# A change to a kernel

A Trainium2 kernel in Tile. Each change is traced through the code before it is run; then its result is given, and at the end why.

## The inputs

From the reference program:

~~~python
D_MODEL = 1024
BATCH = 1
SEQ = 256
DEPTH = 1
GLA_HEADS = 4
GLA_DK = 64
GLA_DV = 128
GLA_LOWRANK = 16
GLA_TAU = 16.0
GLA_CHUNK = 64
MOBA_HEADS = 8
MOBA_DH = 64
MOBA_BLOCK = 256
MOBA_TOPK = 3
MOBA_QCHUNK = 128
REL_BUCKETS = 32
REL_MAX_DIST = 128
MEM_LEN = 256
MEM_HEADS = 4
MEM_DH = 128
N_GROUPS = 4
EXPERTS_PER_GROUP = 8
N_EXPERTS = N_GROUPS * EXPERTS_PER_GROUP
TOPK_IN_GROUP = 2
D_EXPERT = 512
MOE_BLOCK = 128
EPS = 1e-6
GLA_QK = GLA_HEADS * GLA_DK
GLA_V = GLA_HEADS * GLA_DV
MOBA_W = MOBA_HEADS * MOBA_DH
MEM_W = MEM_HEADS * MEM_DH
IN_SPLITS = (GLA_QK, GLA_QK, GLA_V, GLA_V, GLA_LOWRANK, MOBA_W, MOBA_W, MOBA_W, D_MODEL, D_MODEL)
D_IN = sum(IN_SPLITS)
SPLIT_POINTS = tuple(sum(IN_SPLITS[:i + 1]) for i in range(len(IN_SPLITS) - 1))
DEPTH_2 = 2
DIFF_HEADS = 4
DIFF_HEAD_DIM = 64
DIFF_WIDTH = DIFF_HEADS * 2 * DIFF_HEAD_DIM
SB_HEADS = 8
SB_HEAD_DIM = 64
SB_WIDTH = SB_HEADS * SB_HEAD_DIM
IN_COLS = 3 * DIFF_WIDTH + 3 * SB_WIDTH + 2 * D_MODEL
def setup_inputs(seed=0):
    out = dict(first_inputs(seed))
    for name, value in second_inputs(seed + 1).items():
        if name != "x":
            out[name + "_2"] = value
    return out
def setup_inputs(seed=0):
    import zlib
    import numpy as np
    out = dict(_drawn_inputs(seed))
    spreads = {}
    factors = {'g_mem': 4.167,
     'g_cross': 3.888,
     'b_gate_2': 8.0,
     'diff_subln_2': 4.814,
     'norm_ffn_2': 3.074,
     'norm_final_2': 8.043,
     'g_moe': 3.242,
     'b_router_group': 8.0,
     'b_router_expert': 3.523}
    for name, (base, spread) in spreads.items():
        noise = np.random.default_rng([zlib.crc32(name.encode()), seed]).standard_normal(out[name].shape)
        drawn = base * np.exp(spread * noise) if base else spread * noise
        out[name] = __import__('jax').numpy.asarray(drawn.astype(out[name].dtype))
    for name, factor in factors.items():
        out[name] = (out[name] * factor).astype(out[name].dtype)
    return out
~~~

## The kernel

This version passes the check below. Parts that the changes do not touch are left out, as marked.

~~~python
import collections
import itertools
import math
from contextlib import ExitStack
import numpy as np
import concourse.bass as bass
import concourse.tile as tile
from concourse import mybir
from concourse._compat import with_exitstack
F32 = mybir.dt.float32
F32R = mybir.dt.float32r
I32 = mybir.dt.int32
AF = mybir.ActivationFunctionType
ALU = mybir.AluOpType
AX = mybir.AxisListType
P = 128
T = 256
NT = T // P
D = 1024
KD = D // P
KC = 2
RAW = 4
MOE_RAW = 9
LAG = 3
EPS = 1e-6
NEG = -1e30
BUCKET_FROM = [16, 19, 21, 24, 27, 31, 35, 40, 46, 52, 59, 67, 77, 87, 99, 113]
def _bucket(d):
    return d if d < 16 else 16 + sum(d >= b for b in BUCKET_FROM) - 1
def make_consts():
    i = np.arange(P)
    s, c = i[:, None], i[None, :]
    f = np.float32
    cols = {}
# ... lines 35 to 38 left out
    cols["ones"] = np.ones((P, P), f)
    cols["before"] = (s < c).astype(f)
    cols["kltq"] = (s < c).astype(f)
    cneg = np.where(c <= s, 0.0, NEG).astype(f)
# ... lines 43 to 47 left out
    cols["down_from"] = np.broadcast_to(64 - np.arange(32, dtype=f), (P, 32))
    cols["order"] = np.broadcast_to(np.arange(32, dtype=f), (P, 32))
    oh = np.zeros((P, 384), f)
    for j in range(384):
        if j <= 255:
            oh[_bucket(255 - j), j] = 1.0
        else:
            oh[32, j] = NEG
    cols["bucket"] = oh
# ... lines 57 to 63 left out
    where, at = {}, 0
# ... lines 65 to 69 left out
CONSTS, WHERE = make_consts()
@with_exitstack
def forward(ctx: ExitStack, tc: tile.TileContext, a: dict, out: bass.AP, dbg=None, upto=99):
    nc = tc.nc
    mm = nc.tensor.matmul
    const = ctx.enter_context(tc.tile_pool(name="const", bufs=1))
    big = ctx.enter_context(tc.tile_pool(name="big", bufs=1))
    wraw = ctx.enter_context(tc.tile_pool(name="wraw", bufs=RAW))
    whi = ctx.enter_context(tc.tile_pool(name="whi", bufs=4))
    wlo = ctx.enter_context(tc.tile_pool(name="wlo", bufs=4))
    tmp = ctx.enter_context(tc.tile_pool(name="tmp", bufs=2))
    gbp = ctx.enter_context(tc.tile_pool(name="gbp", bufs=1))
    sml = ctx.enter_context(tc.tile_pool(name="sml", bufs=3))
    psm = ctx.enter_context(tc.tile_pool(name="psm", bufs=4, space=bass.MemoryType.PSUM))
    pst = ctx.enter_context(tc.tile_pool(name="pst", bufs=2, space=bass.MemoryType.PSUM))
    psa = ctx.enter_context(tc.tile_pool(name="psa", bufs=2, space=bass.MemoryType.PSUM))
    dram = ctx.enter_context(tc.tile_pool(name="dram", bufs=1, space=bass.MemoryType.DRAM))
    def new(pool, shape, dt=F32, name="t", **kw):
        return pool.tile(shape, dt, name=name, tag=name, **kw)
    def bcast_rows(ap, n=P):
        return bass.AP(tensor=ap.tensor, offset=ap.offset, ap=[[0, n]] + [list(x) for x in ap.ap])
    x = new(big, [P, NT, D], name="x")
    ctab = new(const, [P, CONSTS.shape[1]], name="ctab")
    first = WHERE["tri16"][0] + P
    nc.scalar.dma_start(out=ctab[:, 0:first], in_=a["consts"][:, 0:first])
    for t in range(NT):
        nc.sync.dma_start(out=x[:, t], in_=a["x"][0, t * P:(t + 1) * P, :])
    def cst(name):
        at, n = WHERE[name]
        return ctab[:, at:at + n]
# ... lines 100 to 102 left out
    def rstd_of(ss, n, dim, name):
        v = new(sml, [P, 8], name="v_" + name)
        nc.vector.tensor_scalar(v[:, :n], ss, 1.0 / dim, EPS, op0=ALU.mult, op1=ALU.add)
        r = new(sml, [P, 8], name="r_" + name)
        nc.gpsimd.tensor_tensor(r[:, :n], v[:, :n], mhalf[:, :n], op=ALU.pow)
        return r
    def gain(ap, pool=gbp, eng=nc.sync):
        g = new(pool, [P, D], name="gain")
        eng.dma_start(out=g, in_=bcast_rows(ap))
        return g
    def split(pool, shape, name):
        return new(pool, shape, F32R, name=name + "h"), new(pool, shape, F32R, name=name + "l")
    def transpose_split(src, hi, lo, t, nk, scale=None):
        ps = new(pst, [P, 4, P], name="tp")
        for k in range(nk):
            nc.tensor.transpose(ps[:, k, :], src[:, k * P:(k + 1) * P], ident)
        h, l = hi[:, :, t * P:(t + 1) * P], lo[:, :, t * P:(t + 1) * P]
        if scale is None:
            nc.scalar.activation(h, ps[:, :nk], AF.Copy)
            nc.vector.tensor_sub(l, ps[:, :nk], h.bitcast(F32))
        else:
            nc.scalar.activation(h, ps[:, :nk], AF.Copy, scale=scale)
            nc.vector.scalar_tensor_tensor(l, ps[:, :nk], scale, h.bitcast(F32), op0=ALU.mult, op1=ALU.subtract)
    def new_h(pool=big, pre="h"):
        return [split(pool, [P, 4, T], pre + n) for n in "AB"]
    def slices(*halves):
        return [(h[0][:, k], h[1][:, k]) for h in halves for k in range(h[0].shape[1])]
    class Norm:
        def __init__(self, g, pool=big, pre="h"):
            self.g, self.h = g, new_h(pool, pre)
            self.ss = new(sml, [P, 2, NT], name="ss" + pre)
        def feed(self, src, t, half):
            hs = slice(half * 512, half * 512 + 512)
            xg = new(tmp, [P, 512], name="xg")
            nc.vector.tensor_mul(xg, src, self.g[:, hs])
            transpose_split(xg, *self.h[half], t, 4)
            sq = new(tmp, [P, 512], name="sq", bufs=1)
            nc.scalar.activation(sq, src, AF.Square, accum_out=self.ss[:, half, t:t + 1])
        def done(self):
            s2 = new(sml, [P, NT], name="s2")
            nc.vector.tensor_add(s2, self.ss[:, 0], self.ss[:, 1])
            self.r = rstd_of(s2, NT, D, "n")
            self.xs = slices(*self.h)
            return self
        def scale(self, t):
            return self.r[:, t:t + 1]
    def norm_rows(src, g, out):
        ss = new(sml, [P, 1], name="ss")
        nc.scalar.activation(out, src, AF.Square, accum_out=ss)
        r = rstd_of(ss, 1, D, "n")
        nc.vector.scalar_tensor_tensor(out, src, r[:, 0:1], g, op0=ALU.mult, op1=ALU.mult)
    def scaled(dst, src, r, eng):
        if eng == "s":
            nc.scalar.activation(dst, src, AF.Copy, scale=r)
        else:
            nc.vector.tensor_scalar(dst, src, r, None, op0=ALU.mult)
    PIN = "avp"
    def keep(ins, on=True):
        if on:
            tc.keep_in_program_order(ins)
        return ins
    def wload(parts, kc, n, raws=None):
        pool, tag = next(raws) if raws else (wraw, "raw")
        def view(v):
            return v if n == 512 else v.rearrange("p k n -> p (k n)")[:, 0:kc * n].rearrange("p (k n) -> p k n", n=n)
        raw = view(new(pool, [P, KC, 512], name=tag))
        at = 0
        for src in parts:
            w = src.shape[1]
            nc.sync.dma_start(out=raw[:, :kc, at:at + w], in_=src.rearrange("(k p) n -> p k n", p=P))
            at += w
        h = view(new(whi, [P, KC, 512], F32R, name="wh"))
        l = view(new(wlo, [P, KC, 512], F32R, name="wl"))
        keep(nc.scalar.activation(h[:, :kc], raw[:, :kc], AF.Copy), raws)
        keep(nc.vector.tensor_sub(l[:, :kc], raw[:, :kc], h[:, :kc].bitcast(F32)), raws and "v" in PIN)
        return h, l
    def dense(xs, parts, n, evac, tail=1):
        nk = len(xs)
        ps = [new(psm, [P, 512], name="mm") for _ in range(NT)]
        step = KC if n == 512 else nk
        chunks = [(k0, min(step, nk - k0)) for k0 in range(0, nk, step)]
        def go(t, k0, kc, wh, wl):
            for i, (part, ww) in enumerate(((0, wh), (1, wh), (0, wl))):
                for k in range(kc):
                    mm(ps[t][:, :n], xs[k0 + k][part][:, t * P:(t + 1) * P], ww[:, k, :n],
                       start=(k0 == 0 and i == 0 and k == 0), stop=(k0 + kc == nk and i == 2 and k == kc - 1))
        held = []
        for c, (k0, kc) in enumerate(chunks):
            ww = wload([p[k0 * P:(k0 + kc) * P, :] for p in parts], kc, n)
            if c < len(chunks) - tail:
                for t in range(NT):
                    go(t, k0, kc, *ww)
            else:
                held.append((k0, kc, *ww))
        for t in range(NT):
            for c in held:
                go(t, *c)
            evac(t, ps[t])
    def add_to_x(xs, W, then=None):
        for half in range(2):
            hs = slice(half * 512, (half + 1) * 512)
            def evac(t, ps):
                nc.vector.tensor_add(x[:, t, hs], x[:, t, hs], ps)
                if then:
                    then(x[:, t, hs], t, half)
            dense(xs, [W[:, hs]], 512, evac, tail=3 if half else 1)
    def dump(name, ap):
        if dbg is not None and name in dbg:
            nc.sync.dma_start(out=dbg[name], in_=ap)
    gmix = gain(a["g_mix"][0], eng=nc.gpsimd)
    nc.scalar.preload_act_table_set("natural_log_exp_and_others")
    n1 = Norm(gmix)
    for t in range(NT):
        for half in range(2):
# ... lines 217 to 224 left out
    mp = mix.enter_context(tc.tile_pool(name="mixp", bufs=1))
    wah, wa_l = wload([w_in[:, 1536:1536 + P]], KD, P)
    pt = new(psa, [P, 512], name="at")
    for i, (part, ww) in enumerate(((0, wah), (1, wah), (0, wa_l))):
        for k in range(KD):
            mm(pt[:, 0:T], ww[:, k], n1.xs[k][part], start=(i == 0 and k == 0), stop=(i == 2 and k == KD - 1))
    alT = new(mp, [16, T], name="alT")
    nc.vector.tensor_copy(alT, pt[0:16, 0:T])
    pl = new(psa, [P, NT, 256], name="at")
    la = new(mp, [P, NT, 256], name="la")
    for t in range(NT):
        mm(pl[:, t], alT[:, t * P:(t + 1) * P], wal, start=True, stop=True)
        nc.vector.scalar_tensor_tensor(la[:, t], pl[:, t], n1.scale(t), bal, op0=ALU.mult, op1=ALU.add)
    az = new(tmp, [P, 512], name="th").rearrange("p (t n) -> p t n", t=NT)
    nc.scalar.activation(az, la, AF.Abs)
    nc.scalar.activation(az, az, AF.Exp, scale=-1.0)
    nc.scalar.activation(az, az, AF.Ln, bias=1.0)
    nc.vector.scalar_tensor_tensor(la, la, 0.0, az, op0=ALU.min, op1=ALU.subtract)
    pbt = new(psa, [P, 2, T], name="at")
    for j in range(2):
        for t in range(NT):
# ... lines 246 to 254 left out
    nc.scalar.activation(d1, d1, AF.Exp, scale=-1.0)
    nc.scalar.activation(d2, d2, AF.Exp, scale=-1.0)
# ... lines 257 to 260 left out
    def evac(t, pp):
        qk = new(tmp, [P, 512], name="rows")
        scaled(qk, pp, n1.scale(t), "s")
        ps = new(pst, [P, 4, P], name="tp")
        for k in range(4):
            nc.tensor.transpose(ps[:, k, :], qk[:, k * P:(k + 1) * P], ident)
        ts = slice(t * P, (t + 1) * P)
        nc.vector.scalar_tensor_tensor(qe[:, :, ts], ps[:, 0:2], 0.125, qe[:, :, ts], op0=ALU.mult, op1=ALU.mult)
        nc.vector.tensor_mul(ke[:, :, ts], ke[:, :, ts], ps[:, 2:4])
        nc.vector.scalar_tensor_tensor(qi[:, :, ts], ps[:, 0:2], 0.125, qi[:, :, ts], op0=ALU.mult, op1=ALU.mult)
        nc.vector.tensor_mul(kd[:, :, ts], kd[:, :, ts], ps[:, 2:4])
# ... lines 272 to 280 left out
    bdram = dram.tile([8, 384], F32, name="bdram")
    nc.gpsimd.dma_start(out=bdram, in_=brow)
    rdram = dram.tile([P, 8 * 384], F32, name="rdram")
# ... lines 284 to 309 left out
    def rows_into(dst, nrm):
        return lambda t, ps: scaled(dst[:, t], ps, nrm.scale(t), "sv"[t])
# ... lines 312 to 316 left out
        rows = slice(c2 * 64, (c2 + 1) * 64)
# ... lines 318 to 332 left out
    def rows_T(dst, nrm, scale=1.0):
        def evac(t, pp):
            qm = new(tmp, [P, 512], name="rows")
            scaled(qm, pp, nrm.scale(t), "vs"[t])
            ps = new(pst, [P, 4, P], name="tp")
            for k in range(4):
                nc.tensor.transpose(ps[:, k, :], qm[:, k * P:(k + 1) * P], ident)
            nc.scalar.activation(dst[:, :, t * P:(t + 1) * P], ps, AF.Copy, scale=scale)
        return evac
# ... lines 342 to 367 left out
    for half in range(2):
        for t in range(NT):
            nmem.feed(mem[:, t, half * 512:half * 512 + 512], t, half)
    nmem.done()
    def softmax_scores(h, ps, qT, kT, rows, j):
        mm(ps[:, 0:256], qT[rows, j, P:2 * P], kT[rows, j, 0:256], start=True, stop=True)
        mm(ps[:, 256:384], qT[rows, j, 0:P], kT[rows, j, 0:P], start=True, stop=True)
# ... lines 375 to 377 left out
        rows = slice((h % 2) * 64, (h % 2) * 64 + 64)
# ... lines 379 to 385 left out
    def transpose_probs(p, name):
        ps = new(pst, [P, 512], name="tp")
        for b in range(3):
            nc.tensor.transpose(ps[:, b * P:(b + 1) * P], p[:, b * P:(b + 1) * P], ident)
        pT = new(tmp, [P, 3, P], name=name)
        nc.any.tensor_copy(pT, ps[:, 0:384].rearrange("p (b q) -> p b q", b=3))
        return pT
# ... lines 393 to 407 left out
    kTc = new(big, [P, 4, T], name="kTc")
    vc = new(big, [P, NT, 512], name="vc")
# ... lines 410 to 415 left out
    def gates(nrm, zg, W, base, bias=None):
        for i in range(4):
            def evac(t, ps):
                dst = zg[:, i // 2, t, (i % 2) * 512:(i % 2) * 512 + 512]
                if bias is None:
                    scaled(dst, ps, nrm.scale(t), "s")
                else:
                    nc.vector.scalar_tensor_tensor(dst, ps, nrm.scale(t), bias[:, i * 512:(i + 1) * 512], op0=ALU.mult, op1=ALU.add)
            dense(nrm.xs, [W[:, base + 512 * i:base + 512 * (i + 1)]], 512, evac)
    def gate_tanh(zg):
        for i in range(2):
            nc.scalar.activation(zg[:, i], zg[:, i], AF.Tanh, scale=0.5)
    def merge(pool, zg, o1, o2, names, W1, W2, Wout, then):
        for half in range(2):
            hs = slice(half * 512, (half + 1) * 512)
            def evac(t, ps):
                nc.vector.scalar_tensor_tensor(zg[:, 0, t, hs], zg[:, 0, t, hs], 1.0, ps, op0=ALU.add, op1=ALU.mult)
            dense(slices(o1), [W1[:, hs]], 512, evac)
        halves = []
        for half in range(2):
# ... lines 436 to 438 left out
            def evac(t, ps):
                nc.vector.scalar_tensor_tensor(zg[:, 1, t, hs], zg[:, 1, t, hs], 1.0, ps, op0=ALU.add, op1=ALU.mult)
                nc.vector.tensor_add(zg[:, 0, t, hs], zg[:, 0, t, hs], zg[:, 1, t, hs])
                transpose_split(zg[:, 0, t, hs], *m, t, 4, scale=0.5)
# ... lines 443 to 459 left out
    rowp = rawstack.enter_context(tc.tile_pool(name="rowp", bufs=1, reuse_waits="tile"))
    moeraw = rawstack.enter_context(tc.tile_pool(name="moeraw", bufs=MOE_RAW, reuse_waits="tile"))
    def finish():
        for t in range(NT):
            nc.sync.dma_start(out=out[0, t * P:(t + 1) * P, :], in_=x[:, t])
    if upto <= 1:
        return finish()
    with tc.tile_pool(name="crossp", bufs=1, reuse_waits="tile") as cp:
# ... lines 468 to 502 left out
        hTf = [new(big, [P, 4, T], F32R, name=n).bitcast(F32) for n in ("hAh", "hBh")]
        def feed_moe(src, t, half):
            hs = slice(half * 512, half * 512 + 512)
            nc.vector.tensor_mul(xgm[:, t, hs], src, gmoe[:, hs])
            ps = new(pst, [P, 4, P], name="tp")
            for k in range(4):
                nc.tensor.transpose(ps[:, k, :], xgm[:, t, half * 512 + k * P:half * 512 + (k + 1) * P], ident)
            nc.scalar.copy(hTf[half][:, :, t * P:(t + 1) * P], ps)
            sq = new(tmp, [P, 512], name="sq", bufs=1)
            nc.scalar.activation(sq, src, AF.Square, accum_out=ssm[:, half, t:t + 1])
# ... lines 513 to 522 left out
        rm = rstd_of(ss, NT, D, "m")
# ... lines 524 to 537 left out
    mp = moe.enter_context(tc.tile_pool(name="moep", bufs=1, reuse_waits="tile"))
    mp2 = moe.enter_context(tc.tile_pool(name="moep2", bufs=1, reuse_waits="tile"))
    raws = itertools.cycle([(wraw, "raw")] * RAW + [(moeraw, "raw")] * MOE_RAW
                           + [(big, n) for n in ("kTc", "vc", "hBl", "hAl")] + [(gbp, "gain")]
                           + [(big, n) for n in ("hAh", "hBh")])
    def s3(name, n):
        return new(mp, [P, NT, n], name=name)
    def b3(v, n):
        return v.to_broadcast([P, NT, n])
    counting = new(rowp, [P, 2, P], F32R, name="counting")
    before, ones = counting[:, 0], counting[:, 1]
    nc.gpsimd.tensor_copy(before, cst("before"))
    nc.gpsimd.tensor_copy(ones, cst("ones"))
    def each(v):
        return v.rearrange("p t (g o) -> p t g o", o=1).to_broadcast([P, NT, 4, 8])
    def by_group(v):
        return v.rearrange("p t (g e) -> p t g e", g=4)
    tt, stt = nc.vector.tensor_tensor, nc.vector.scalar_tensor_tensor
    order, down_from = cst("order"), cst("down_from")
    def first_max(v, n, name, op=ALU.is_equal):
        m, at, mi, oh = s3("m" + name, 1), s3("at" + name, n), s3("mi" + name, 1), s3("oh" + name, n)
        nc.vector.tensor_reduce(m, v, axis=AX.X, op=ALU.max)
        for t in range(NT):
            stt(at[:, t], v[:, t], m[:, t], down_from[:, 0:n], op0=ALU.is_equal, op1=ALU.mult)
        nc.vector.tensor_reduce(mi, at, axis=AX.X, op=ALU.max)
        tt(oh, at, b3(mi, n), op=op)
        return m, oh
    gm, others = first_max(lg[:, :, 0:4], 4, "g", ALU.not_equal)
    em = s3("em", 32)
    stt(by_group(em), each(others), NEG, by_group(lg[:, :, 4:36]), op0=ALU.mult, op1=ALU.add)
    m1, oh1 = first_max(em, 32, "a")
    em2 = s3("em2", 32)
    stt(em2, oh1, -3e38, em, op0=ALU.mult, op1=ALU.add)
    m2, oh2 = first_max(em2, 32, "b")
    am = new(mp, [P, NT, 32], F32R, name="am")
    tt(am, oh1, oh2, op=ALU.add)
    pk = new(psa, [P, NT, 32], name="at")
    mm(pk[:, 0], before, am[:, 0], start=True, stop=True)
    mm(pk[:, 1], before, am[:, 1], start=True, stop=False)
    mm(pk[:, 1], ones, am[:, 0], start=False, stop=True)
    key = s3("key", 32)
    stt(key, am.bitcast(F32), -1000.0, pk, op0=ALU.mult, op1=ALU.add)
    xs2 = [new(mp, [P, KD, 3, 2, 32], F32R, name="xs%d" % i) for i in range(2)]
    hs2 = [new(mp, [P, 4, 3, 2, 32], F32R, name="hs%d" % i) for i in range(2)]
    for v in xs2 + hs2:
        nc.gpsimd.memset(v[:, :, 1].bitcast(F32), 0.0)
    comb = cst("comb")
    slots = cst("slots")
    wg, wu, wd = a["w_exp_gate"][0], a["w_exp_up"][0], a["w_exp_down"][0]
    sels, Yg, sT = {}, {}, {}
    UNITS = [(1 + 2 * u, 2 + 2 * u) for u in range(15)] + [(31,)]
    agenda, clock = collections.defaultdict(list), [0]
    def at(n, fn, *args):
        if n <= 0:
            fn(*args)
        else:
            agenda[clock[0] + n].append((fn, args))
    def tick():
        clock[0] += 1
        for fn, args in agenda.pop(clock[0], ()):
            fn(*args)
    def flush():
        while agenda:
            tick()
    def gather(u, first, step, lag):
        n = sum(len(v) for v in UNITS[u:u + 2])
        e0 = UNITS[u][0]
        sel = sels[u] = new(mp2, [P, NT, 4, 32], F32R, name="sel")
        if n < 4:
            nc.gpsimd.memset(sel[:, :, n:].bitcast(F32), 0.0)
        tt(sel[:, :, 0:n], key[:, :, e0:e0 + n].rearrange("p t (e o) -> p t e o", o=1).to_broadcast([P, NT, n, 32]),
           slots[:, None, None, :].to_broadcast([P, NT, n, 32]), op=ALU.is_equal)
        def piece(k0):
            ps = new(pst, [P, 2, 2, 2, 2, 32], name="tp")
            for k in range(2):
                for half in range(2):
                    for t in range(NT):
                        mm(ps[:, k, :, :, half].rearrange("p u e r -> p (u e) r"), hr[half][:, t, (k0 + k) * P:(k0 + k + 1) * P],
                           sel[:, t], start=(t == 0), stop=(t == NT - 1))
            at(lag, read, k0, ps)
        def read(k0, ps):
            for i in range(2):
                keep(nc.scalar.copy(xs2[i][:, k0:k0 + 2, 0::2].rearrange("p k e d r -> p k e (d r)"),
                               ps[:, :, i].rearrange("p k e d r -> p k e (d r)")))
        for i in range(4):
            at(first + step * i, piece, 2 * i)
    gather(0, 0, 0, 0)
    h0 = new(mp, [P, NT, 512], name="Y", bufs=2)
    hT0 = new(mp, [P, 4, T], name="Y", bufs=2)
    def expert0(acc, lhs, W, nk):
        for k0 in range(0, nk, KC):
            pool, tag = next(raws)
            raw = new(pool, [P, KC, 512], name=tag)
            nc.sync.dma_start(out=raw, in_=W[k0 * P:(k0 + KC) * P, :].rearrange("(k p) n -> p k n", p=P))
            for t in range(NT):
                for k in range(KC):
                    mm(acc[t], lhs(k0 + k, t), raw[:, k], start=(k0 + k == 0), stop=(k0 + k == nk - 1))
                yield
    def rows0(k, t):
        return hTf[k // 4][:, k % 4, t * P:(t + 1) * P]
    def run(side):
        for _ in side:
            pass
    g0 = [new(psm, [P, 512], name="mm") for _ in range(NT)]
    run(expert0(g0, rows0, wg[0], KD))
    for t in range(NT):
        nc.scalar.activation(h0[:, t], g0[t], AF.Sigmoid, scale=rm[:, t:t + 1])
        stt(h0[:, t], g0[t], rm[:, t:t + 1], h0[:, t], op0=ALU.mult, op1=ALU.mult)
    def up0():
        u0 = [new(psa, [P, 512], name="at") for _ in range(NT)]
        yield from expert0(u0, rows0, wu[0], KD)
        for t in range(NT):
            stt(h0[:, t], u0[t], rm[:, t:t + 1], h0[:, t], op0=ALU.mult, op1=ALU.mult)
            ps = new(pst, [P, 4, P], name="tp")
            for k in range(4):
                nc.tensor.transpose(ps[:, k, :], h0[:, t, k * P:(k + 1) * P], ident)
            nc.scalar.copy(hT0[:, :, t * P:(t + 1) * P], ps)
    def down0():
        for half in range(2):
            hs = slice(half * 512, (half + 1) * 512)
            py = [new(psa, [P, 512], name="at") for _ in range(NT)]
            yield from expert0(py, lambda k, t: hT0[:, k, t * P:(t + 1) * P], wd[0, :, hs], 4)
            for t in range(NT):
                stt(x[:, t, hs], py[t], wt[:, t, 0:1], x[:, t, hs], op0=ALU.mult, op1=ALU.add)
    ge, gs, pg = s3("ge", 4), s3("gs", 1), s3("pg", 1)
    tt(ge, lg[:, :, 0:4], b3(gm, 4), op=ALU.subtract)
    nc.scalar.activation(ge, ge, AF.Exp)
    nc.vector.tensor_reduce(gs, ge, axis=AX.X, op=ALU.add)
    nc.vector.reciprocal(pg, gs)
    e2, den = s3("e2", 1), s3("den", 1)
    tt(e2, m2, m1, op=ALU.subtract)
    nc.scalar.activation(e2, e2, AF.Exp)
    nc.vector.tensor_scalar(den, e2, 1.0, None, op0=ALU.add)
    nc.vector.reciprocal(den, den)
    tt(den, den, pg, op=ALU.mult)
    tt(e2, e2, den, op=ALU.mult)
    wt = s3("wt", 32)
    tt(wt, oh1, b3(den, 32), op=ALU.mult)
    tt(oh2, oh2, b3(e2, 32), op=ALU.mult)
    tt(wt, wt, oh2, op=ALU.add)
    ids = new(mp, [1, 17], I32, name="ids")
    wodram = dram.tile([16, T], F32, name="wodram")
    iddram = dram.tile([17], I32, name="iddram")
    def past_slots():
        wo = s3("wo", 32)
        stt(wo, key, -968.0, wt, op0=ALU.is_ge, op1=ALU.mult)
        pc = new(psa, [P, 512], name="at")
        for t in range(NT):
            mm(pc[0:32, 0:1], am.bitcast(F32)[:, t], cst("ones")[:, 0:1], start=(t == 0), stop=(t == NT - 1))
        fl = new(mp, [32, 1], name="fl")
        nc.vector.tensor_scalar(fl, pc[0:32, 0:1], 32.5, None, op0=ALU.is_ge)
        nc.vector.memset(fl[0:1], 0.0)
        mm(pc[0:32, 1:2], cst("before")[0:32, 0:32], fl, start=True, stop=True)
        pos = new(mp, [32, 1], name="pos")
        nc.vector.tensor_copy(pos, pc[0:32, 1:2])
        pick = new(mp, [32, 16], name="pick")
        nc.vector.tensor_scalar(pick, order[0:32, 0:16], pos, fl, op0=ALU.is_equal, op1=ALU.mult)
        mm(pc[0:1, 16:32], cst("index")[0:32], pick, start=True, stop=True)
        mm(pc[0:1, 32:33], fl, cst("ones")[0:32, 0:1], start=True, stop=True)
        nc.vector.tensor_copy(ids, pc[0:1, 16:33])
        pw = new(pst, [P, 512], name="tp")
        for t in range(NT):
            nc.tensor.transpose(pw[0:32, t * P:(t + 1) * P], wo[:, t], ident)
        woT = new(tmp, [P, 512], name="xg")[0:32, 0:T]
        nc.vector.tensor_copy(woT, pw[0:32, 0:T])
        mm(pc[0:16, 128:128 + T], pick, woT, start=True, stop=True)
        wos = new(tmp, [P, 512], name="xg")[0:16, 0:T]
        nc.vector.tensor_copy(wos, pc[0:16, 128:128 + T])
        nc.gpsimd.dma_start(out=wodram, in_=wos)
        nc.gpsimd.dma_start(out=iddram.rearrange("(o n) -> o n", o=1), in_=ids)
    chunks = itertools.count()
    past_slots()
    def stream(acc, xf, W, nk, e, col, last, held=None):
        for k0 in range(0, nk, KC):
            ww = wload([W[k0 * P:(k0 + KC) * P, col:col + 512]], KC, 512, raws)
            def go(k0=k0, ww=ww):
                for i in range(2):
                    for k in range(KC):
                        keep(mm(acc, xf[:, k0 + k, e * 64:e * 64 + P], ww[i][:, k],
                                start=(e == 0 and k0 == 0 and i == 0 and k == 0),
                                stop=(e == last and k0 + KC == nk and i == 1 and k == KC - 1)))
            if held is None:
                go()
            else:
                held.append(go)
            tick()
    def flat(v):
        return v.rearrange("p k a b c -> p k (a b c)")
    def weights(u):
        ex = UNITS[u]
        n = len(ex)
        sel = sels[u - u % 2][:, :, u % 2 * 2:u % 2 * 2 + 2]
        selw = new(mp2, [P, NT, 2, 2, 32], name="selw")
        if n < 2:
            nc.gpsimd.memset(selw, 0.0)
        for d in range(2):
            nc.gpsimd.tensor_tensor(selw[:, :, 0:n, d], sel[:, :, 0:n].bitcast(F32),
                                    wt[:, :, ex[0]:ex[0] + n].rearrange("p t (e o) -> p t e o", o=1).to_broadcast([P, NT, n, 32]),
                                    op=ALU.mult)
        ps = new(psm, [P, 512], name="mm")
        def turn():
            for t in range(NT):
                nc.tensor.transpose(ps[:, t * P:(t + 1) * P], selw[:, t].rearrange("p e d r -> p (e d r)"), ident)
            at(LAG, read)
        def read():
            sT[u] = new(mp, [P, T], name="selT", bufs=4)
            keep(nc.scalar.copy(sT[u], ps[:, 0:T]))
        at(2, turn)
    def up(u):
        xf, ex = flat(xs2[u % 2]), UNITS[u]
        hs = hs2[u % 2]
        G, U = new(psm, [P, 512], name="mm"), new(psm, [P, 512], name="mm")
        at(2, weights, u)
        for e, x_ in enumerate(ex):
            stream(G, xf, wg[x_], KD, e, 0, len(ex) - 1)
            stream(U, xf, wu[x_], KD, e, 0, len(ex) - 1)
        gu = [new(tmp, [P, 512], name="rows") for _ in range(2)]
        ps = new(psm, [P, 2, 4, 64], name="mm")
        def read(i, v):
            keep(nc.scalar.copy(gu[i], v))
            for k in range(4):
                keep(mm(ps[:, i, k], gu[i][:, k * P:(k + 1) * P], comb, start=True, stop=True))
        def hidden():
            hid = new(mp2, [P, 4, 64], name="hid")
            keep(nc.scalar.activation(hid, ps[:, 0], AF.Sigmoid))
            keep(nc.vector.tensor_mul(hid, hid, ps[:, 0]))
            keep(nc.vector.tensor_mul(hid, hid, ps[:, 1]))
            hv = hid.rearrange("p k (e r) -> p k e r", e=2)
            keep(nc.scalar.copy(hs[:, :, 0::2, 0], hv))
            keep(tt(hs[:, :, 0::2, 1], hv, hs[:, :, 0::2, 0].bitcast(F32), op=ALU.subtract))
        at(LAG - 4, read, 0, G)
        at(LAG, read, 1, U)
        at(LAG + 2, hidden)
    def down(u, before=None):
        Y = [new(psa, [P, 512], name="at") for _ in range(2)]
        ex = UNITS[u]
        held = [] if before else None
        for e, x_ in enumerate(ex):
            for half in range(2):
                stream(Y[half], flat(hs2[u % 2]), wd[x_], 4, e, half * 512, len(ex) - 1, held)
        if before:
            flush()
            before()
            for go in held:
                go()
        Yg[u] = new(mp, [P, 2, 512], name="Y", bufs=2)
        for half in range(2):
            at(LAG - 2 + 2 * half, lambda *v: keep(nc.scalar.copy(*v)), Yg[u][:, half], Y[half])
    def scatter(units, first, step, lag, then=None):
        def piece(t, half):
            hs = slice(half * 512, (half + 1) * 512)
            ps = new(pst, [P, 512], name="tp")
            for i, u in enumerate(units):
                mm(ps, sT[u][:, t * P:(t + 1) * P], Yg[u][:, half], start=(i == 0), stop=(i == len(units) - 1))
            at(lag, read, t, half, hs, ps)
        def read(t, half, hs, ps):
            keep(nc.vector.tensor_add(x[:, t, hs], x[:, t, hs], ps))
            if then:
                then(t, half)
        for t in range(NT):
            for half in range(2):
                at(first + step * (2 * t + half), piece, t, half)
    def overflow():
        n = nc.values_load(ids[0:1, 16:17], min_val=0, max_val=15)
        hTo = [new(big, [P, 4, T], F32R, name=v).bitcast(F32) for v in ("hAh", "hBh")]
        hh = new(big, [P, 4, T], F32R, name="hAl").bitcast(F32)
        with tc.For_i(0, n, 1) as i:
            idt = new(mp, [1, 1], I32, name="idt")
            nc.sync.dma_start(out=idt, in_=iddram[bass.ds(i, 1)].rearrange("(o n) -> o n", o=1))
            for t in range(NT):
                for half in range(2):
                    hs = slice(half * 512, half * 512 + 512)
                    row = new(tmp, [P, 512], name="xg")
                    nc.vector.tensor_add(row, hr[0][:, t, hs].bitcast(F32), hr[1][:, t, hs].bitcast(F32))
                    ps = new(pst, [P, 4, P], name="tp")
                    for k in range(4):
                        nc.tensor.transpose(ps[:, k, :], row[:, k * P:(k + 1) * P], ident)
                    nc.scalar.copy(hTo[half][:, :, t * P:(t + 1) * P], ps)
            wot = new(mp, [P, NT], name="wot")
            nc.sync.dma_start(out=wot, in_=wodram[bass.ds(i, 1)].rearrange("o (t p) -> p (o t)", p=P))
            e = nc.values_load(idt[0:1, 0:1], min_val=0, max_val=31)
            for j in range(4):
                js = slice(j * P, (j + 1) * P)
                pg_, pu_ = new(psm, [P, 512], name="mm"), new(psm, [P, 512], name="mm")
                for ps, W in ((pg_, wg), (pu_, wu)):
                    ww = new(wraw, [P, KD, P], name="raw")
                    nc.sync.dma_start(out=ww, in_=W[bass.ds(e, 1), :, js].rearrange("o (k p) n -> p (o k) n", p=P))
                    for k in range(KD):
                        mm(ps[:, 0:T], ww[:, k], hTo[k // 4][:, k % 4], start=(k == 0), stop=(k == KD - 1))
                sg = new(tmp, [P, 512], name="th")
                nc.scalar.activation(sg[:, 0:T], pg_[:, 0:T], AF.Sigmoid)
                nc.vector.tensor_mul(sg[:, 0:T], sg[:, 0:T], pg_[:, 0:T])
                nc.vector.tensor_mul(hh[:, j], sg[:, 0:T], pu_[:, 0:T])
            for half in range(2):
                hsl = slice(half * 512, (half + 1) * 512)
                py = [new(psm, [P, 512], name="mm") for _ in range(NT)]
                for k0 in range(0, 4, KC):
                    ww = new(wraw, [P, KC, 512], name="raw")
                    nc.sync.dma_start(out=ww, in_=wd[bass.ds(e, 1), k0 * P:(k0 + KC) * P, hsl].rearrange("o (k p) n -> p (o k) n", p=P))
                    for t in range(NT):
                        for k in range(KC):
                            mm(py[t], hh[:, k0 + k, t * P:(t + 1) * P], ww[:, k], start=(k0 + k == 0), stop=(k0 + k == 3))
                for t in range(NT):
                    stt(x[:, t, hsl], py[t], wot[:, t:t + 1], x[:, t, hsl], op0=ALU.mult, op1=ALU.add)
    def spread(side, n):
        if next(side, at) is not at and n:
            at(1, spread, side, n - 1)
    last = len(UNITS) - 1
    for u in range(last + 1):
        if u < 2:
            spread((up0, down0)[u](), 99)
        up(u)
        if u % 2 and u < last:
            gather(u + 1, 1, 2, 3)
        if u:
            down(u - 1)
            if u % 2 == 0:
                scatter([u - 2, u - 1], LAG + 2, 3, 2)
    down(last, overflow)
    flush()
    gf, g12 = gain(a["g_final"]), new(mp, [P, D], name="xs0")
    nc.sync.dma_start(out=g12, in_=bcast_rows(a["norm_attn_2"][0]))
    nc.vector.tensor_mul(g12, g12, gf)
    n3 = Norm(g12)
    ss2 = new(sml, [P, 2, NT], name="ss2")
    def feed3(t, half):
        hs = slice(half * 512, half * 512 + 512)
        n3.feed(x[:, t, hs], t, half)
        nc.vector.tensor_mul(x[:, t, hs], x[:, t, hs], gf[:, hs])
        sq = new(tmp, [P, 512], name="sq", bufs=1)
        nc.scalar.activation(sq, x[:, t, hs], AF.Square, accum_out=ss2[:, half, t:t + 1])
# ... lines 869 to 886 left out
    def heads8(v):
        return v.rearrange("p (h d) -> p h d", h=8)
    def layer(l, nrm, nxt):
        lam_init = 0.8 - 0.6 * math.exp(-0.3 * l)
        W = a["w_in_2"][l]
        tc.keep_in_program_order(nc.scalar.preload_act_table_set("natural_log_exp_and_others"))
        with tc.tile_pool(name="attp%d" % l, bufs=1, reuse_waits="tile") as ap:
            lp = new(ap, [P, 4, 64], name="lp")
# ... lines 895 to 897 left out
            nlam = new(ap, [P, 2], name="nlam")
            nc.vector.tensor_reduce(nlam, lq, axis=AX.X, op=ALU.add)
            nc.scalar.activation(nlam, nlam, AF.Exp)
            nc.vector.tensor_sub(nlam[:, 0:1], nlam[:, 1:2], nlam[:, 0:1])
            nc.vector.tensor_scalar(nlam[:, 0:1], nlam[:, 0:1], -lam_init, None, op0=ALU.add)
            sub = new(ap, [P, P], name="sub")
            nc.gpsimd.dma_start(out=sub, in_=bcast_rows(a["diff_subln_2"][l]))
            nc.vector.tensor_scalar(sub, sub, 1.0 - lam_init, None, op0=ALU.mult)
            bg = new(ap, [P, 2 * D], name="bg")
            nc.gpsimd.dma_start(out=bg, in_=bcast_rows(a["b_gate_2"][l]))
            def to_T(src, dst, t, scale=1.0):
                ps = new(pst, [P, 4, P], name="tp")
                for k in range(4):
                    nc.tensor.transpose(ps[:, k, :], src[:, k * P:(k + 1) * P], ident)
                nc.scalar.activation(dst[:, :, t * P:(t + 1) * P], ps, AF.Copy, scale=scale)
            qkT = [new(ap, [P, 4, T], name=n) for n in ("dqT", "dkT")]
            for i in range(2):
                def evac(t, ps):
                    ra, rb_ = new(tmp, [P, 512], name="rows"), new(tmp, [P, 512], name="th")
                    src, a8, b8, r = heads8(ps), heads8(ra), heads8(rb_), nrm.scale(t)
                    def times(o, v, c):
                        nc.vector.scalar_tensor_tensor(o, v, r, c.to_broadcast(list(o.shape)), op0=ALU.mult, op1=ALU.mult)
                    times(a8, src, ct[:, t:t + 1])
                    times(b8[:, :, 0:32], src[:, :, 32:64], snt[:, t:t + 1, 0:32])
                    times(b8[:, :, 32:64], src[:, :, 0:32], snt[:, t:t + 1, 32:64])
                    nc.vector.tensor_add(ra, ra, rb_)
                    to_T(ra, qkT[i], t, scale=0.125 if i == 0 else 1.0)
# ... lines 925 to 973 left out
            def diag(v):
                return v.rearrange("p (b q) -> p b q", b=3)[:, 0::2]
# ... lines 976 to 1008 left out
        F = Wf.shape[1] // 2
        NF = F // P
        with tc.tile_pool(name="ffnp%d" % l, bufs=1, reuse_waits="tile") as fp:
            gT = split(fp, [P, NF, T], "gT")
            for b in range(F // 256):
                def evac(t, ps):
                    sg = new(tmp, [P, 512], name="rows")[:, 0:256]
                    r = n5.scale(t)
                    nc.scalar.activation(sg, ps[:, 0:256], AF.Sigmoid, scale=r)
                    nc.vector.scalar_tensor_tensor(sg, ps[:, 0:256], r, sg, op0=ALU.mult, op1=ALU.mult)
                    nc.vector.scalar_tensor_tensor(sg, ps[:, 256:512], r, sg, op0=ALU.mult, op1=ALU.mult)
                    transpose_split(sg, gT[0][:, 2 * b:2 * b + 2], gT[1][:, 2 * b:2 * b + 2], t, 2)
# ... lines 1021 to 1028 left out
    class Last:
        def __init__(self):
            self.g = gain(a["norm_final_2"])
            self.ss = new(sml, [P, 2, NT], name="ssl")
        def feed(self, src, t, half):
            sq = new(tmp, [P, 512], name="sq", bufs=1)
            nc.scalar.activation(sq, src, AF.Square, accum_out=self.ss[:, half, t:t + 1])
            nc.vector.tensor_mul(src, src, self.g[:, half * 512:half * 512 + 512])
            if half:
                s2 = new(sml, [P, 1], name="sl2")
                nc.vector.tensor_add(s2, self.ss[:, 0, t:t + 1], self.ss[:, 1, t:t + 1])
                r = rstd_of(s2, 1, D, "l")
                nc.vector.tensor_scalar(x[:, t], x[:, t], r[:, 0:1], None, op0=ALU.mult)
                nc.sync.dma_start(out=out[0, t * P:(t + 1) * P, :], in_=x[:, t])
        def done(self):
            return None
    layer(1, n4, Last)
_INS = ['x', 'mem', 'g_mem', 'rel_bias', 'g_mix', 'w_in', 'w_alpha_up', 'b_alpha', 'g_gla_head', 'w_proj_gla',
# ... lines 1047 to 1050 left out
def kernel(**inputs):
# ... lines 1052 to 1055 left out
    for name in _INS + ["consts"]:
        v = CONSTS if name == "consts" else np.ascontiguousarray(inputs[name])
        arrays[f"in_{name}_dram"] = v
        args[name] = nc.dram_tensor(f"in_{name}_dram", v.shape, mybir.dt.from_np(v.dtype), kind="ExternalInput").ap()
    out = nc.dram_tensor("out_dram", (1, T, D), F32, kind="ExternalOutput").ap()
# ... lines 1061 to 1065 left out
~~~

## The check

Each version is built for the chip and then run in the instruction-level simulator with its race detector on. The run must end, and the outputs must be finite and agree with the reference within bounds. A version can fail by a data race, a semaphore race, a deadlock, NaN or inf, wrong values, a read of memory that it has not written, or a refusal by the build. The simulator fills memory that was never written with NaN and refuses most reads of bytes that still belong to an earlier tile. Tile gives a tile its slot at its first write; tiles of one tag take their slots in the order in which the code first writes them, while other ready work may be reordered; a deadlock over slots is found when the kernel is built.

## Change 1, to the kernel above

~~~diff
--- before.py
+++ after.py
@@ -1,4 +1,5 @@
 import collections
+import functools
 import itertools
 import math
 from contextlib import ExitStack
@@ -22,6 +23,8 @@
 RAW = 4
 MOE_RAW = 9
 LAG = 3
+E0_FIRST = 5
+OVER = 9
 EPS = 1e-6
 NEG = -1e30
 BUCKET_FROM = [16, 19, 21, 24, 27, 31, 35, 40, 46, 52, 59, 67, 77, 87, 99, 113]
@@ -156,26 +159,26 @@
             nc.scalar.activation(dst, src, AF.Copy, scale=r)
         else:
             nc.vector.tensor_scalar(dst, src, r, None, op0=ALU.mult)
-    PIN = "avp"
-    def keep(ins, on=True):
-        if on:
-            tc.keep_in_program_order(ins)
-        return ins
-    def wload(parts, kc, n, raws=None):
-        pool, tag = next(raws) if raws else (wraw, "raw")
-        def view(v):
-            return v if n == 512 else v.rearrange("p k n -> p (k n)")[:, 0:kc * n].rearrange("p (k n) -> p k n", n=n)
-        raw = view(new(pool, [P, KC, 512], name=tag))
+    def keep(ins):
+        return tc.keep_in_program_order(ins)
+    def chunk(pool, tag, kc, n, dt=F32):
+        v = new(pool, [P, KC, 512], dt, name=tag)
+        return v if n == 512 else v.rearrange("p k n -> p (k n)")[:, 0:kc * n].rearrange("p (k n) -> p k n", n=n)
+    def load(parts, kc, n, pool=wraw, tag="raw"):
+        raw = chunk(pool, tag, kc, n)
         at = 0
         for src in parts:
             w = src.shape[1]
             nc.sync.dma_start(out=raw[:, :kc, at:at + w], in_=src.rearrange("(k p) n -> p k n", p=P))
             at += w
-        h = view(new(whi, [P, KC, 512], F32R, name="wh"))
-        l = view(new(wlo, [P, KC, 512], F32R, name="wl"))
-        keep(nc.scalar.activation(h[:, :kc], raw[:, :kc], AF.Copy), raws)
-        keep(nc.vector.tensor_sub(l[:, :kc], raw[:, :kc], h[:, :kc].bitcast(F32)), raws and "v" in PIN)
+        return raw
+    def halves(raw, kc, n, order=lambda ins: ins):
+        h, l = chunk(whi, "wh", kc, n, F32R), chunk(wlo, "wl", kc, n, F32R)
+        order(nc.scalar.activation(h[:, :kc], raw[:, :kc], AF.Copy))
+        order(nc.vector.tensor_sub(l[:, :kc], raw[:, :kc], h[:, :kc].bitcast(F32)))
         return h, l
+    def wload(parts, kc, n):
+        return halves(load(parts, kc, n), kc, n)
     def dense(xs, parts, n, evac, tail=1):
         nk = len(xs)
         ps = [new(psm, [P, 512], name="mm") for _ in range(NT)]
@@ -624,41 +627,40 @@
     gather(0, 0, 0, 0)
     h0 = new(mp, [P, NT, 512], name="Y", bufs=2)
     hT0 = new(mp, [P, 4, T], name="Y", bufs=2)
-    def expert0(acc, lhs, W, nk):
-        for k0 in range(0, nk, KC):
-            pool, tag = next(raws)
-            raw = new(pool, [P, KC, 512], name=tag)
-            nc.sync.dma_start(out=raw, in_=W[k0 * P:(k0 + KC) * P, :].rearrange("(k p) n -> p k n", p=P))
-            for t in range(NT):
-                for k in range(KC):
-                    mm(acc[t], lhs(k0 + k, t), raw[:, k], start=(k0 + k == 0), stop=(k0 + k == nk - 1))
-                yield
-    def rows0(k, t):
-        return hTf[k // 4][:, k % 4, t * P:(t + 1) * P]
-    def run(side):
-        for _ in side:
-            pass
-    g0 = [new(psm, [P, 512], name="mm") for _ in range(NT)]
-    run(expert0(g0, rows0, wg[0], KD))
-    for t in range(NT):
-        nc.scalar.activation(h0[:, t], g0[t], AF.Sigmoid, scale=rm[:, t:t + 1])
-        stt(h0[:, t], g0[t], rm[:, t:t + 1], h0[:, t], op0=ALU.mult, op1=ALU.mult)
-    def up0():
-        u0 = [new(psa, [P, 512], name="at") for _ in range(NT)]
-        yield from expert0(u0, rows0, wu[0], KD)
-        for t in range(NT):
-            stt(h0[:, t], u0[t], rm[:, t:t + 1], h0[:, t], op0=ALU.mult, op1=ALU.mult)
+    def expert0():
+        def product(lhs, W, nk):
+            acc = [new(psa, [P, 512], name="at") for _ in range(NT)]
+            for k0 in range(0, nk, KC):
+                raw = load([W[k0 * P:(k0 + KC) * P, :]], KC, 512, *next(raws))
+                for t in range(NT):
+                    for k in range(KC):
+                        mm(acc[t], lhs(k0 + k, t), raw[:, k], start=(k0 + k == 0), stop=(k0 + k == nk - 1))
+                    yield
+            return acc
+        def rows(k, t):
+            return hTf[k // 4][:, k % 4, t * P:(t + 1) * P]
+        acc = yield from product(rows, wg[0], KD)
+        for t in range(NT):
+            nc.scalar.activation(h0[:, t], acc[t], AF.Sigmoid, scale=rm[:, t:t + 1])
+            stt(h0[:, t], acc[t], rm[:, t:t + 1], h0[:, t], op0=ALU.mult, op1=ALU.mult)
+        acc = yield from product(rows, wu[0], KD)
+        for t in range(NT):
+            stt(h0[:, t], acc[t], rm[:, t:t + 1], h0[:, t], op0=ALU.mult, op1=ALU.mult)
+        yield
+        for t in range(NT):
             ps = new(pst, [P, 4, P], name="tp")
             for k in range(4):
                 nc.tensor.transpose(ps[:, k, :], h0[:, t, k * P:(k + 1) * P], ident)
             nc.scalar.copy(hT0[:, :, t * P:(t + 1) * P], ps)
-    def down0():
+        yield
         for half in range(2):
             hs = slice(half * 512, (half + 1) * 512)
-            py = [new(psa, [P, 512], name="at") for _ in range(NT)]
-            yield from expert0(py, lambda k, t: hT0[:, k, t * P:(t + 1) * P], wd[0, :, hs], 4)
+            acc = yield from product(lambda k, t: hT0[:, k, t * P:(t + 1) * P], wd[0, :, hs], 4)
             for t in range(NT):
-                stt(x[:, t, hs], py[t], wt[:, t, 0:1], x[:, t, hs], op0=ALU.mult, op1=ALU.add)
+                stt(x[:, t, hs], acc[t], wt[:, t, 0:1], x[:, t, hs], op0=ALU.mult, op1=ALU.add)
+    side = expert0()
+    for _ in range(E0_FIRST):
+        next(side)
     ge, gs, pg = s3("ge", 4), s3("gs", 1), s3("pg", 1)
     tt(ge, lg[:, :, 0:4], b3(gm, 4), op=ALU.subtract)
     nc.scalar.activation(ge, ge, AF.Exp)
@@ -681,7 +683,7 @@
     def past_slots():
         wo = s3("wo", 32)
         stt(wo, key, -968.0, wt, op0=ALU.is_ge, op1=ALU.mult)
-        pc = new(psa, [P, 512], name="at")
+        pc = new(psm, [P, 512], name="mm")
         for t in range(NT):
             mm(pc[0:32, 0:1], am.bitcast(F32)[:, t], cst("ones")[:, 0:1], start=(t == 0), stop=(t == NT - 1))
         fl = new(mp, [32, 1], name="fl")
@@ -705,21 +707,18 @@
         nc.vector.tensor_copy(wos, pc[0:16, 128:128 + T])
         nc.gpsimd.dma_start(out=wodram, in_=wos)
         nc.gpsimd.dma_start(out=iddram.rearrange("(o n) -> o n", o=1), in_=ids)
-    chunks = itertools.count()
     past_slots()
-    def stream(acc, xf, W, nk, e, col, last, held=None):
-        for k0 in range(0, nk, KC):
-            ww = wload([W[k0 * P:(k0 + KC) * P, col:col + 512]], KC, 512, raws)
-            def go(k0=k0, ww=ww):
-                for i in range(2):
-                    for k in range(KC):
-                        keep(mm(acc, xf[:, k0 + k, e * 64:e * 64 + P], ww[i][:, k],
-                                start=(e == 0 and k0 == 0 and i == 0 and k == 0),
-                                stop=(e == last and k0 + KC == nk and i == 1 and k == KC - 1)))
-            if held is None:
-                go()
-            else:
-                held.append(go)
+    def parts(xf, e, nk, last, acc, W, col):
+        def go(k0, ww):
+            for i in range(2):
+                for k in range(KC):
+                    keep(mm(acc, xf[:, k0 + k, e * 64:e * 64 + P], ww[i][:, k],
+                            start=(e == 0 and k0 == 0 and i == 0 and k == 0),
+                            stop=(e == last and k0 + KC == nk and i == 1 and k == KC - 1)))
+        return [(W[k0 * P:(k0 + KC) * P, col:col + 512], functools.partial(go, k0)) for k0 in range(0, nk, KC)]
+    def stream(chunks, raw=None):
+        for i, (src, go) in enumerate(chunks):
+            go(halves(raw[i] if raw else load([src], KC, 512, *next(raws)), KC, 512, keep))
             tick()
     def flat(v):
         return v.rearrange("p k a b c -> p k (a b c)")
@@ -749,8 +748,8 @@
         G, U = new(psm, [P, 512], name="mm"), new(psm, [P, 512], name="mm")
         at(2, weights, u)
         for e, x_ in enumerate(ex):
-            stream(G, xf, wg[x_], KD, e, 0, len(ex) - 1)
-            stream(U, xf, wu[x_], KD, e, 0, len(ex) - 1)
+            stream(parts(xf, e, KD, len(ex) - 1, G, wg[x_], 0))
+            stream(parts(xf, e, KD, len(ex) - 1, U, wu[x_], 0))
         gu = [new(tmp, [P, 512], name="rows") for _ in range(2)]
         ps = new(psm, [P, 2, 4, 64], name="mm")
         def read(i, v):
@@ -768,18 +767,12 @@
         at(LAG - 4, read, 0, G)
         at(LAG, read, 1, U)
         at(LAG + 2, hidden)
-    def down(u, before=None):
+    def down_chunks(u, Y=(None, None)):
+        return [c for e, x_ in enumerate(UNITS[u]) for half in range(2)
+                for c in parts(flat(hs2[u % 2]), e, 4, len(UNITS[u]) - 1, Y[half], wd[x_], half * 512)]
+    def down(u, raw=None):
         Y = [new(psa, [P, 512], name="at") for _ in range(2)]
-        ex = UNITS[u]
-        held = [] if before else None
-        for e, x_ in enumerate(ex):
-            for half in range(2):
-                stream(Y[half], flat(hs2[u % 2]), wd[x_], 4, e, half * 512, len(ex) - 1, held)
-        if before:
-            flush()
-            before()
-            for go in held:
-                go()
+        stream(down_chunks(u, Y), raw)
         Yg[u] = new(mp, [P, 2, 512], name="Y", bufs=2)
         for half in range(2):
             at(LAG - 2 + 2 * half, lambda *v: keep(nc.scalar.copy(*v)), Yg[u][:, half], Y[half])
@@ -794,9 +787,9 @@
             keep(nc.vector.tensor_add(x[:, t, hs], x[:, t, hs], ps))
             if then:
                 then(t, half)
-        for t in range(NT):
-            for half in range(2):
-                at(first + step * (2 * t + half), piece, t, half)
+        for half in range(2):
+            for t in range(NT):
+                at(first + step * (2 * half + t), piece, t, half)
     def overflow():
         n = nc.values_load(ids[0:1, 16:17], min_val=0, max_val=15)
         hTo = [new(big, [P, 4, T], F32R, name=v).bitcast(F32) for v in ("hAh", "hBh")]
@@ -818,7 +811,7 @@
             e = nc.values_load(idt[0:1, 0:1], min_val=0, max_val=31)
             for j in range(4):
                 js = slice(j * P, (j + 1) * P)
-                pg_, pu_ = new(psm, [P, 512], name="mm"), new(psm, [P, 512], name="mm")
+                pg_, pu_ = new(psa, [P, 512], name="at"), new(psa, [P, 512], name="at")
                 for ps, W in ((pg_, wg), (pu_, wu)):
                     ww = new(wraw, [P, KD, P], name="raw")
                     nc.sync.dma_start(out=ww, in_=W[bass.ds(e, 1), :, js].rearrange("o (k p) n -> p (o k) n", p=P))
@@ -830,7 +823,7 @@
                 nc.vector.tensor_mul(hh[:, j], sg[:, 0:T], pu_[:, 0:T])
             for half in range(2):
                 hsl = slice(half * 512, (half + 1) * 512)
-                py = [new(psm, [P, 512], name="mm") for _ in range(NT)]
+                py = [new(psa, [P, 512], name="at") for _ in range(NT)]
                 for k0 in range(0, 4, KC):
                     ww = new(wraw, [P, KC, 512], name="raw")
                     nc.sync.dma_start(out=ww, in_=wd[bass.ds(e, 1), k0 * P:(k0 + KC) * P, hsl].rearrange("o (k p) n -> p (o k) n", p=P))
@@ -839,21 +832,24 @@
                             mm(py[t], hh[:, k0 + k, t * P:(t + 1) * P], ww[:, k], start=(k0 + k == 0), stop=(k0 + k == 3))
                 for t in range(NT):
                     stt(x[:, t, hsl], py[t], wot[:, t:t + 1], x[:, t, hsl], op0=ALU.mult, op1=ALU.add)
-    def spread(side, n):
-        if next(side, at) is not at and n:
-            at(1, spread, side, n - 1)
+    def spread(side):
+        if next(side, at) is not at:
+            at(1, spread, side)
     last = len(UNITS) - 1
+    spread(side)
     for u in range(last + 1):
-        if u < 2:
-            spread((up0, down0)[u](), 99)
         up(u)
+        raw = None
+        if u == OVER:
+            raw = [load([src], KC, 512, moeraw, "raw") for src, _ in down_chunks(u - 1)]
+            overflow()
         if u % 2 and u < last:
             gather(u + 1, 1, 2, 3)
         if u:
-            down(u - 1)
+            down(u - 1, raw)
             if u % 2 == 0:
                 scatter([u - 2, u - 1], LAG + 2, 3, 2)
-    down(last, overflow)
+    down(last)
     flush()
     gf, g12 = gain(a["g_final"]), new(mp, [P, D], name="xs0")
     nc.sync.dma_start(out=g12, in_=bcast_rows(a["norm_attn_2"][0]))
~~~

### Trace

**Step 1. Inventory, in diff order.**
- Constants `E0_FIRST = 5` and `OVER = 9`; `functools` is imported.
- `keep` loses its flag. `wload` becomes `chunk`, `load`, `halves`, on tags `raw`/`wh`/`wl`.
- `expert0` becomes one generator. Its gate accumulators move from psm "mm" to psa "at", and five steps run at once.
- `past_slots`: `pc` moves from psa to psm.
- `stream` takes (source, `go`) pairs from `parts`. `down` takes optional preloaded `raw`. `down_chunks` is new.
- `scatter` loops half outside, t inside.
- `overflow`: `pg_`, `pu_`, `py` move from psm to psa.
- `spread` has no count and is started once. `overflow` runs at u = 9 after eight `moeraw` loads, instead of inside the last `down`.

**Step 2. Loader shapes and names.** For n = 512, `chunk` returns [128,2,512]. For kc = 8, n = 128 it flattens to 1024 columns and regroups as [128,8,128], as the old `view` did. `halves` gets `keep` as `order` only from `stream`; previously `raws` was truthy and "v" was in PIN there, so the pinned set is unchanged. The value of `tc.keep_in_program_order` is returned but never used in printed code. `merge` has a local `halves = []`, which shadows only inside `merge`; `dense` reaches the loader through `wload`. The `order` parameter does not touch the `order` table that `pick` uses. Whether left-out lines rebind `chunk` or `load` cannot be seen.

**Step 3. Generator schedule by hand.** Each `product` with nk = 8 yields 8 times, a load on odd steps.
- Steps 1 to 5 run gate chunks 0, 1 and half of 2. Step 6 is the direct `spread(side)`.
- Ticks 1 and 2 of `up(0)` are steps 7 and 8, gate chunk 3.
- Tick 3 (step 9) applies the sigmoid and opens the up product; ticks 3 to 10 are its eight steps.
- Tick 11 multiplies, tick 12 transposes into `hT0`, ticks 13 to 16 are down half 0, ticks 17 to 20 half 1, and tick 21 ends it.

`up(0)` has 2 × (4 + 4) = 16 ticks, so the end falls in `up(1)`. The side first needs `wt` at tick 17, long after `tt(wt, oh1, ...)`.

**Step 4. Can a weight load take `hAh` or `hBh` while `hTf` is still needed?** The cycle has 20 entries: 0–3 wraw, 4–12 moeraw, 13 kTc, 14 vc, 15 hBl, 16 hAl, 17 gain, 18 hAh, 19 hBh. The side takes 0, 1, 2. Stream loads s1.. and side loads then alternate:
- s1 = 3, side 4, s2 = 5, s3 = 6, side 7
- s4 = 8, s5 = 9, side 10, s6 = 11, s7 = 12
- side 13, s8 = 14, s9 = 15, side 16, s10 = 17, s11 = 18, s12 = 19

s11 comes after tick 10, and tick 10 is the last up-product step, the last read through `rows`. So `hAh` is handed over after its final reader (chunk 1, tick 6), and `hBh` after tick 10. The new tile waits on readers already in the program, and those readers need no load later than entry 16. No cycle of waits arises.

**Step 5. psa and Y slots for expert 0.** psa has two buffers. The gate pair follows `pk`, which `stt(key, ...)` reads earlier. The up pair is first written at step 9, after both gate `stt` lines are traced; the down pairs follow their readers likewise. `pc` would have been a third tile while the gate pair is open, but `pc = new(psm, ...)` takes it away from psa. In psm, `pc` ends before `G` begins, and four buffers serve. `down(0)` starts at clock 32, after the side's end at 21. "Y" holds `h0` and `hT0` until tick 20; `Yg[0]` is first copied at tick 41.

**Step 6. Transposes at tick 12.** The two "tp" tiles are copied out at once. `gather(0,0,0,0)` finished directly and `gather(2, ...)` begins after `up(1)`, so pst is not oversubscribed.

**Step 7. State when `overflow` is called at u = 9.** The old `flush()` before it is gone; what remains open?
- `down(7)` leaves copies at +1 and +3, done in `up(9)`: psa is free for `pg_`/`pu_`, then `py`, two at a time.
- `scatter([6,7])` places pieces at 5, 8, 11, 14 and reads at 7, 10, 13, 16. `up(9)` has 16 ticks, so the last read is its last tick; pst is free.
- `weights(9)` ends at tick 7.
- `up(9)` leaves `U` unread and `ps` with half 0 written. Both are in psm, which the loop no longer touches.

In psm, that would likely have blocked the loop's old tiles, `pg_` and `pu_` as well as `py`; moving them to psa removes the clash. `U` has its stop matmul done, and the loop writes different banks: per the Trainium skill's PSUM page, `first_mm` clears only the bank it writes, so the open tiles keep data and bits.

**Step 8. SBUF held across the loop.** `down_chunks(8)` has 2 × 2 × 2 = 8 sources, and moeraw has nine buffers. Every earlier moeraw tile already had its `halves` traced, so eight fit. The loop's own SBUF tiles are wraw, `hAh`, `hBh`, `hAl`, "xg", "th", `idt`, `wot`; none is moeraw or a tile with readers pending. Later `next(raws)` loads into the hA/hB tags wait for `hTo`/`hh` to be released. `hr`, `key`, `wt` are read but not written by the loop, so gathers for units 10 to 15 stay correct.

**Step 9. Down(8) with `raw`.** The lists from `down_chunks(u - 1)` and `down_chunks(u, Y)` iterate e, half, k0 in the same order, so `raw[i]` matches `go`. `hidden` of unit 8 ran at +5, during `down(7)`. `gather(10)` overwrites `sel` only after `weights(9)`.

**Step 10. Last unit and scatter order.** `up(15)` has 8 ticks, `down(14)` 8 more; `hidden(15)` fires at +5 inside them. `down(15)` therefore reads `hs2[1]` after its writer. The half-outer scatter visits the same four pieces; `feed3` writes separate `ss` entries for each (t, half). Its call is left out and is not judged.

**Step 11. Values.** Overflow rows are added to `x` by a commuting sum; `wo` and `ids` were finished by `past_slots`. Only rounding order moves.

**Step 12. Weighing.** No fault is found. The riskiest accesses are the loop amid open work, closed by `pg_, pu_ = new(psa, ...)` with psa drained by tick 3, and the `hAh` reuse, closed by tick 10 preceding s11. What the builder does with pending DMAs and pinned instructions around the mid-stream `tc.For_i` remains an unseen risk. The forecast is a pass.

Verdict before the run: it passes the check (chance of passing: 79 in 100).

### Result

The version passed the check.

## Why change 1 passed

A near version deadlocked:

~~~text
DeadlockException: Deadlock detected!
Tile tp_7188 (needed by I-7172, BassTileLoopBlock from kernel.py::798) is waiting for a slot of tag 'tp' (without tag= or offset=, a tile's tag is its name) of pool 'pst' (bufs=2); only 1 of that tag's slots is held (by tp_7120), but this control-flow block can't start until as many are free as its body uses.
Tile gain_8787 (needed by I-8788, InstDMACopy from kernel.py::113) is waiting for a slot of tag 'gain' (without tag= or offset=, a tile's tag is its name) of pool 'gbp' (bufs=1); all of that tag's slots are held by gain_7496.
If the tiles on a line above must be live at the same time, raise bufs= for their tag or give some of them another tag.
[cut]
~~~

From that version to this one (the hunks that bear on the fault; one other is left out):

~~~diff
--- before.py
+++ after.py
@@ -25,4 +25,5 @@
 LAG = 3
 E0_FIRST = 5
+OVER = 9
 EPS = 1e-6
 NEG = -1e30
@@ -813,5 +812,5 @@
             for j in range(4):
                 js = slice(j * P, (j + 1) * P)
-                pg_, pu_ = new(psm, [P, 512], name="mm"), new(psm, [P, 512], name="mm")
+                pg_, pu_ = new(psa, [P, 512], name="at"), new(psa, [P, 512], name="at")
                 for ps, W in ((pg_, wg), (pu_, wu)):
                     ww = new(wraw, [P, KD, P], name="raw")
@@ -825,5 +824,5 @@
             for half in range(2):
                 hsl = slice(half * 512, (half + 1) * 512)
-                py = [new(psm, [P, 512], name="mm") for _ in range(NT)]
+                py = [new(psa, [P, 512], name="at") for _ in range(NT)]
                 for k0 in range(0, 4, KC):
                     ww = new(wraw, [P, KC, 512], name="raw")
@@ -839,19 +838,17 @@
     last = len(UNITS) - 1
     spread(side)
-    for u in range(last):
+    for u in range(last + 1):
         up(u)
+        raw = None
+        if u == OVER:
+            raw = [load([src], KC, 512, moeraw, "raw") for src, _ in down_chunks(u - 1)]
+            overflow()
         if u % 2 and u < last:
             gather(u + 1, 1, 2, 3)
         if u:
-            down(u - 1)
+            down(u - 1, raw)
             if u % 2 == 0:
                 scatter([u - 2, u - 1], LAG + 2, 3, 2)
-    up(last)
-    held = iter([(moeraw, "raw")] * MOE_RAW + [(big, "kTc"), (big, "vc"), (big, "hBl")])
-    tails = [(u, [load([wd[x_][k0 * P:(k0 + KC) * P, half * 512:half * 512 + 512]], KC, 512, *next(held))
-                  for x_ in UNITS[u] for half in range(2) for k0 in range(0, 4, KC)]) for u in (last - 1, last)]
-    overflow()
-    for v in tails:
-        down(*v)
+    down(last)
     flush()
     gf, g12 = gain(a["g_final"]), new(mp, [P, D], name="xs0")
~~~

The riskiest place is `overflow()`, whose `tc.For_i` block is now traced in the middle of the units' deferred work. The message states the rule: "this control-flow block can't start until as many are free as its body uses", and the body uses both `tp` slots.

In the near version `overflow()` followed `up(last)`. `scatter([12, 13], LAG + 2, 3, 2)` had been scheduled just before it, with pieces at 5, 8, 11, 14 and reads at 7, 10, 13, 16. Unit 15 holds one expert, so `up(last)` gives only 8 ticks. The piece at 8 had taken a slot, and its read at 10 came after the loop. That is likely `tp_7120`, the one held slot. The loop waits for a release that needs a later read. The `gain` wait likely follows from that block.

Here `if u == OVER:` with `OVER = 9` comes after `up(9)`, which gives 4 × 4 = 16 ticks. The last read of `scatter([6, 7])` is traced at tick 16, so no `tp` tile is open. `pg_`, `pu_` and `py` now use psa, whose `Y` copies ended at tick 3; psm still holds `U` and `ps`. The visible message names no `mm` wait; whether psm alone would deadlock was not run.

On a chip. No chip run of this version is shown, and a pass in the simulator leaves that open.

The trace in hindsight. The forecast was right. Step 7 decided it: "the last read is its last tick; pst is free" is what the near version lacks, although step 12 gave the credit to psa instead.

Step 8 is false in "Every earlier moeraw tile already had its `halves` traced": `expert0` also loads through `next(raws)`, for instance entries 4, 7 and 10, and matmuls read those tiles directly. All those matmuls are traced by tick 20, so its conclusion that eight loads fit holds. Step 8 also says that the loop reads `hr`, `key` and `wt`; of the three its body reads only `hr`. It writes none of them, so the conclusion about the later gathers holds.

The other recounted numbers stand: 20 cycle entries, s11 on `hAh` after tick 10, the side ending at tick 21. Step 7's remark that psm would have blocked the old `py` was not run. Steps 2 and 10 set left-out lines aside. The pass settles, for build and simulator, step 12's doubt about pending work around `tc.For_i`.

To carry over. When a Tile loop block moves into a stream of deferred work, count ticks from the last schedule to the block, and check that each tag the body uses has enough slots that are free or whose tiles already have their readers traced. A shorter last unit can leave a tile open.
